# A change to a kernel

A Trainium2 kernel in Tile for eight cores. Each change is traced through the code before it is run; then its result is given, and at the end why.

## The inputs

From the reference program:

~~~python
D_MODEL = 2048
BATCH = 1
SEQ = 512
DEPTH = 1
CHUNK = 64
MIX_WIDTH = D_MODEL
SSM_WIDTH = MIX_WIDTH // 2
POOL_WIDTH = MIX_WIDTH - SSM_WIDTH
SSM_GROUP = 16
SSM_GROUPS = SSM_WIDTH // SSM_GROUP
SSM_STATE = 64
POOL_WINDOWS = (2, 4, 8, 16)
POOL_GROUPS = len(POOL_WINDOWS)
POOL_GROUP = POOL_WIDTH // POOL_GROUPS
D_FF = ((8 * D_MODEL // 3 + 255) // 256) * 256
EPS = 1e-6
DT_MIN = 1e-3
DT_MAX = 1e-1
kernel_name = "hybrid_s5_multiscale_pool_block"
_drawn_inputs = setup_float32
def setup_float32(seed: int = 0) -> dict:
    key = jax.random.key(0)
    ks = jax.random.split(key, 24)
    f32 = jnp.float32
    nrm = lambda k, shape, s: jax.random.normal(k, shape, f32) * s
    gain = lambda k, shape: 1.0 + 0.02 * jax.random.normal(k, shape, f32)
    G, P, H = SSM_GROUPS, SSM_STATE, SSM_GROUP
    lam_im0 = jnp.pi * jnp.arange(P, dtype=f32)
    return {
        "x": jax.random.normal(ks[0], (BATCH, SEQ, D_MODEL), f32),
        "norm_mix": gain(ks[1], (DEPTH, D_MODEL)),
        "w_in": nrm(ks[2], (DEPTH, D_MODEL, MIX_WIDTH), D_MODEL ** -0.5),
        "lambda_re": -0.5 + 0.01 * jax.random.normal(ks[3], (DEPTH, G, P), f32),
        "lambda_im": lam_im0 + 0.01 * jax.random.normal(ks[4], (DEPTH, G, P), f32),
        "log_step": jax.random.uniform(ks[5], (DEPTH, G), f32, math.log(DT_MIN), math.log(DT_MAX)),
        "b_re": nrm(ks[6], (DEPTH, G, P, H), (2.0 * H) ** -0.5),
        "b_im": nrm(ks[7], (DEPTH, G, P, H), (2.0 * H) ** -0.5),
        "c_re": nrm(ks[8], (DEPTH, G, H, P), (2.0 * P) ** -0.5),
        "c_im": nrm(ks[9], (DEPTH, G, H, P), (2.0 * P) ** -0.5),
        "d_skip": nrm(ks[10], (DEPTH, G, H), 1.0),
        "w_glu": nrm(ks[11], (DEPTH, SSM_WIDTH, SSM_WIDTH), SSM_WIDTH ** -0.5),
        "b_glu": nrm(ks[12], (DEPTH, SSM_WIDTH), 0.01),
        "w_pool": nrm(ks[13], (DEPTH, POOL_GROUPS, POOL_GROUP, POOL_GROUP), POOL_GROUP ** -0.5),
        "b_pool": nrm(ks[14], (DEPTH, POOL_GROUPS, POOL_GROUP), 0.01),
        "pool_scale": gain(ks[15], (DEPTH, POOL_WIDTH)),
        "w_out": nrm(ks[16], (DEPTH, MIX_WIDTH, D_MODEL), MIX_WIDTH ** -0.5),
        "norm_ffn": gain(ks[17], (DEPTH, D_MODEL)),
        "w_gate": nrm(ks[18], (DEPTH, D_MODEL, D_FF), D_MODEL ** -0.5),
        "w_up": nrm(ks[19], (DEPTH, D_MODEL, D_FF), D_MODEL ** -0.5),
        "w_down": nrm(ks[20], (DEPTH, D_FF, D_MODEL), D_FF ** -0.5),
        "norm_final": gain(ks[21], (D_MODEL,)),
    }
def setup_float32(seed=0):
    import zlib
    import numpy as np
    out = dict(_drawn_inputs(seed))
    spreads = {}
    factors = {'norm_mix': 4.434,
     'lambda_re': 64.0,
     'lambda_im': 31.0,
     'log_step': 31.904,
     'b_re': 43.608,
     'b_im': 44.04,
     'c_re': 43.84,
     'c_im': 43.552,
     'b_glu': 186.409,
     'b_pool': 8.0,
     'pool_scale': 5.025,
     'norm_ffn': 12.511,
     'norm_final': 21.157}
    for name, (base, spread) in spreads.items():
        noise = np.random.default_rng([zlib.crc32(name.encode()), seed]).standard_normal(out[name].shape)
        drawn = base * np.exp(spread * noise) if base else spread * noise
        out[name] = __import__('jax').numpy.asarray(drawn.astype(out[name].dtype))
    for name, factor in factors.items():
        out[name] = (out[name] * factor).astype(out[name].dtype)
    return out
def setup_inputs():
    return {k: jnp.asarray(v).astype(jnp.bfloat16) for k, v in setup_float32(0).items()}
~~~

## The kernel

This version passes the check below.

~~~python
from contextlib import ExitStack
import ml_dtypes
import numpy as np
import concourse.bass as bass
from concourse import mybir
F32 = mybir.dt.float32
BF = mybir.dt.bfloat16
ALU = mybir.AluOpType
ACT = mybir.ActivationFunctionType
AX = ("core_a", "core_b", "hbm")
NCH = 64
T = 8
L = 512
D = 2048
DFF = 704
EPS = 1e-6
TWO_PI = 6.283185307179586
C1 = 6.28125
C2 = float(np.float32(0.0019350051879882812))
C3 = TWO_PI - C1 - C2
MAGIC = 12582912.0
def input_shard_spec():
    g = (None, AX)
    return {
        "x": (None, AX, None),
        "w_out": (None, None, AX),
        "w_glu": (None, None, AX),
        "b_glu": g,
        "lambda_re": g + (None,),
        "lambda_im": g + (None,),
        "log_step": g,
        "b_re": g + (None, None),
        "b_im": g + (None, None),
        "c_re": g + (None, None),
        "c_im": g + (None, None),
        "d_skip": g + (None,),
        "norm_ffn": g,
        "w_gate": (None, None, AX),
        "w_up": (None, None, AX),
        "w_down": (None, AX, None),
    }
def _consts():
    p = np.arange(128)
    f = {}
    f["ident"] = np.eye(128)
    f["halves"] = p[:, None] % 64 == p[None, :] % 64
    f["tok"] = p[:, None] % 64 == np.arange(64)[None, :]
    gp = p // 64
    f["gp"] = np.stack([gp == 0, gp == 1, -1.0 * (gp == 0), -1.0 * (gp == 1)], 1)
    cg = (p // 16) % 2
    f["cg"] = np.stack([cg == 0, cg == 1], 1)
    f["mult"] = np.tile(np.concatenate([np.arange(8), 8.0 * np.arange(NCH), np.arange(9)]), (128, 1))
    f["sel"] = np.concatenate([(p[:, None] % 16 + 16 * h) == np.arange(32)[None, :] for h in range(2)], 1)
    f["bd"] = p[:, None] // 16 == p[None, :] // 16
    f["jsum"] = p[:, None] % 16 == p[None, :] % 16
    off, cols, n = {}, [], 0
    for k, v in f.items():
        off[k] = (n, n + v.shape[1])
        n += v.shape[1]
        cols.append(v.astype(np.float32))
    fc = np.concatenate(cols, 1).astype(ml_dtypes.bfloat16)
    band = np.zeros((8, 128, 176), ml_dtypes.bfloat16)
    for r in range(8):
        w = (2, 4, 8, 16)[r // 2]
        d = np.arange(144)[None, :] - p[:, None]
        full = np.where((d >= 0) & (d < w), 1.0 / w, 0.0) - (d == 0)
        band[r, :, 0:144] = full
        cnt = np.minimum(np.arange(1, 17), w)[None, :]
        first = np.where((d[:, :16] >= 0) & (d[:, :16] < w), 1.0 / cnt, 0.0) - (d[:, :16] == 0)
        hi = first.astype(ml_dtypes.bfloat16)
        band[r, :, 144:160] = hi
        band[r, :, 160:176] = first - hi.astype(np.float64)
    return fc, off, band.reshape(1024, 176)
def kernel(tc, ins, outs):
    nc = tc.nc
    mul, add, sub = ALU.mult, ALU.add, ALU.subtract
    fc_np, off, band_np = _consts()
    fc_d = nc.inline_tensor(fc_np, name="c_bf")
    band_d = nc.inline_tensor(band_np, name="c_band")
    V, G, S, P, TE = nc.vector, nc.gpsimd, nc.sync, nc.scalar, nc.tensor
    pools = {}
    def open_pool(name, kind="sbuf", **kw):
        es = ExitStack()
        p = es.enter_context((tc.sbuf_pool if kind == "sbuf" else tc.psum_pool)(name=name, bufs=1, **kw))
        pools[name] = p
        return p, es
    KEEP = set("sq wg wu w5 hT00 hT01 hT10 hT11 ho st_own st ff rff xr gfin fc vA vB ones mhalf ones_bf sts rt drt jsf".split())
    PA = set("xo xT_own0 xT_own1 xT0 xT1 xg0 xg1 w_in Zr0 Zi0 Zr1 Zi1 junk zm01 zm02 zm03 zm04 zm11 zm12 zm13 zm14 cnr cni bnr bni c20 c21 em chp chr chw smp smr smw vec vecb nmx".split())
    PB = set("wd part0 part1 part2 part3 recv0 recv1 recv2 recv3 yo0 yo1 yo2 yo3 fin0 fin1 fin2 fin3".split())
    PC = set("pl_own pl0 pl1 g_own gT0 gT1 y_own0 y_own1 yT0 yT1 t1 t2 zin z t3 t4 h320 h321 hg0 hg1 hb sg0 sg1".split())
    def t(name, shape, dt=F32, **kw):
        pool = "sb" if name in KEEP else "pa" if name in PA else "pb" if name in PB else "pc" if name in PC else "mid" if "ps2" not in pools else "pb"
        return pools[pool].tile(shape, dt, name=name, **kw)
    sb, es_sb = open_pool("sb")
    mid, es_mid = open_pool("mid")
    pa, es_pa = open_pool("pa")
    manual = ExitStack()
    manual.enter_context(tc.manual_schedule(engines={mybir.EngineType.SP, mybir.EngineType.PE, mybir.EngineType.DVE, mybir.EngineType.Activation, mybir.EngineType.Pool}))
    ones = t("ones", [128, 128])
    V.memset(ones[:], 1.0)
    mhalf = t("mhalf", [128, 4])
    V.memset(mhalf[:], -0.5)
    ones_bf = t("ones_bf", [128, 1], BF)
    V.memset(ones_bf[:], 1.0)
    xo = t("xo", [128, 1024], BF)
    for h, q in ((0, S), (1, P)):
        q.dma_start(out=xo[64 * h:64 * h + 64, :], in_=ins["x"][0, :, 1024 * h:1024 * h + 1024])
    fc = t("fc", [128, fc_np.shape[1]], BF)
    G.dma_start(out=fc[:, 0:407], in_=fc_d[:, 0:407])
    nmx = t("nmx", [16, 128], BF)
    P.dma_start(out=nmx[:], in_=ins["norm_mix"][0].rearrange("(k p) -> k p", p=128))
    vec = t("vec", [12, 128], BF)
    ls = t("ls", [4, 2], BF)
    P.dma_start(out=ls[:], in_=ins["log_step"][0].rearrange("(q g) -> q g", g=2))
    G.dma_start(out=vec[4:8, :], in_=ins["lambda_re"][0].rearrange("(q g) p -> q (g p)", g=2))
    G.dma_start(out=vec[8:12, :], in_=ins["lambda_im"][0].rearrange("(q g) p -> q (g p)", g=2))
    warm = t("warm", [128, 1])
    P.activation(warm[:], ones[:, 0:1], ACT.Exp)
    vecb = t("vecb", [20, 128], BF)
    G.dma_start(out=vecb[0:8, :], in_=ins["b_pool"][0].rearrange("k (e p) -> (k e) p", p=128))
    G.dma_start(out=vecb[8:16, :], in_=ins["pool_scale"][0].rearrange("(k p) -> k p", p=128))
    G.dma_start(out=vecb[16:18, :], in_=ins["norm_ffn"][0].rearrange("(k p) -> k p", p=128))
    G.dma_start(out=vecb[18:19, :], in_=ins["b_glu"][:, :])
    G.dma_start(out=vecb[19:20, :], in_=ins["d_skip"][0].rearrange("g h -> (g h)").unsqueeze(0))
    pid = S.partition_id()
    w_in = t("w_in", [128, 16, 2, 128], BF)
    wsrc = ins["w_in"][0].rearrange("(k p) n -> p k n", p=128)
    S.dma_start(out=w_in[:, :, 0, :], in_=wsrc[:, :, bass.ds(pid * 128, 128)])
    cf = {k: fc[:, a:b] for k, (a, b) in off.items()}
    ident, sel = cf["ident"], cf["sel"]
    cn = [t("cnr", [128, 64], BF), t("cni", [128, 64], BF)]
    bn = [t("bnr", [128, 4, 16], BF), t("bni", [128, 4, 16], BF)]
    for i, nm in enumerate(("re", "im")):
        S.dma_start(out=bn[i][:], in_=ins["b_" + nm][0].rearrange("(q g) p h -> (g p) q h", g=2))
    for i, nm in enumerate(("re", "im")):
        S.dma_start(out=cn[i][:], in_=ins["c_" + nm][0].rearrange("g h p -> (g h) p"))
    S.dma_start(out=fc[:, 407:], in_=fc_d[:, 407:])
    wv_load = S.dma_start(out=w_in[:, :, 1, :], in_=wsrc[:, :, bass.ds(pid * 128 + 1024, 128)])
    band = t("band", [128, 176], BF)
    S.dma_start(out=band[:], in_=band_d[bass.ds(pid * 128, 128), :])
    wp = t("wp", [128, 8, 256], BF)
    S.dma_start(out=wp[:], in_=ins["w_pool"][0].rearrange("k (e p) d -> p (k e) d", p=128))
    w_out = t("w_out", [128, 16, 256], BF)
    S.dma_start(out=w_out[:, 8:16], in_=ins["w_out"][0, 1024:2048].rearrange("(k p) n -> p k n", p=128))
    w_glu = t("w_glu", [128, 8, 128], BF)
    S.dma_start(out=w_glu[:], in_=ins["w_glu"][0].rearrange("(k p) n -> p k n", p=128))
    S.dma_start(out=w_out[:, 0:8], in_=ins["w_out"][0, 0:1024].rearrange("(k p) n -> p k n", p=128))
    wg = t("wg", [128, 16, DFF], BF)
    wu = t("wu", [128, 16, DFF], BF)
    w5 = t("w5", [128, 16, 128], BF)
    chain, depth = [], [4]
    def wload(out, in_):
        d = S.dma_start(out=out, in_=in_)
        if len(chain) >= depth[0]:
            tc.add_manual_dep(d.ins, chain[-depth[0]].ins.name, mybir.DependencyInfo(mybir.DependencyClass.Sync, mybir.DependencyReason.DATA), reason="pace")
        chain.append(d)
        return d
    def wsub(nm):
        return ins[nm][0].rearrange("(R e p) n -> p R e n", p=128, e=2)
    def pieces(c0, c1):
        return [(w[:].rearrange("p (R e) n -> p R e n", e=2)[:, R:R + 2, e, c0:c1], wsub(nm)[:, R:R + 2, e, c0:c1]) for e in range(2) for R in range(0, 8, 2) for w, nm in ((wg, "w_gate"), (wu, "w_up"))]
    block = pieces(0, 384)
    for p_ in block[:7]:
        wload(*p_)
    xT_own = [t(f"xT_own{i}", [128, 512], BF) for i in range(2)]
    xT = [t(f"xT{i}", [128, 8, 512], BF) for i in range(2)]
    xr = t("xr", [128, 8, 2, 64], BF)
    hT = [[t(f"hT{i}{k}", [128, 8, 256], BF) for k in range(2)] for i in range(2)]
    ho = t("ho", [128, 8, 8, 16], BF)
    st_own, st = t("st_own", [128, 4]), t("st", [128, 8, 4])
    state = {}
    def collective(shared, n):
        es = ExitStack()
        state["cc"] = es.enter_context(tc.collective(replica_groups=[list(range(8))], shared_outs=[x[:] for x in shared], sems=n))
        state["sems"] = list(state["cc"].sems)
        return es
    def send(dst, src, **kw):
        cc, sem = state["cc"], state["sems"].pop(0)
        inc = cc.remote_dma_broadcast_einops(dst, src, remote_sem=sem, **kw)
        cc.wait_inc(sem, inc, acquire=[dst])
    AGP = "R p f -> S p R f"
    ps, es_ps = open_pool("ps1", "psum")
    cc1 = collective([xT[0], xT[1], xr], 3)
    def r(shape, dt=F32, name="r"):
        return ps.tile(shape, dt, name=name, tag="r", bufs=2)
    def h2(shape, dt=F32, name="h2"):
        return ps.tile(shape, dt, name=name, tag="h2", bufs=2)
    gpf = t("gpf", [128, 6])
    V.tensor_copy(gpf[:, 0:4], cf["gp"])
    V.tensor_copy(gpf[:, 4:6], cf["cg"])
    rho = t("rho", [128, 2, 4, NCH])
    G.memset(rho[:, :, :, 0:1], 0.0)
    junk = t("junk", [128, 1024], BF)
    ssx = t("ssx", [128, 2])
    P.activation(junk[:, 0:512], xo[:, 0:512], ACT.Square, scale=float(D) ** -0.5, accum_out=ssx[:, 0:1])
    halves = t("halves", [128, 128])
    V.tensor_copy(halves[:], cf["halves"])
    V.scalar_tensor_tensor(junk[:, 512:1024], xo[:, 512:1024], 1.0 / D, xo[:, 512:1024], mul, mul, accum_out=ssx[:, 1:2])
    gps = h2([128, 16], BF)
    TE.transpose(gps[:], nmx[:], ident[0:16, 0:16])
    tps = []
    def flip(i):
        tp = r([128, 4, 128], BF)
        for kk in range(4):
            TE.transpose(tp[:, kk, :], xo[:, 512 * i + 128 * kk:512 * i + 128 * kk + 128], ident)
        tps.append(tp[:].rearrange("p k (h t) -> p k h t", h=2))
    flip(0)
    pss = h2([128, 512])
    TE.matmul(pss[:, 0:2], halves[:], ssx[:], start=True, stop=True)
    flip(1)
    gm = t("gm", [128, 16])
    V.tensor_copy(gm[:], gps[:])
    V.tensor_copy(vec[0:4, :].rearrange("q (g p) -> q g p", g=2), ls[:].unsqueeze(2).to_broadcast([4, 2, 64]))
    ms = t("ms", [128, 1])
    pss1 = t("pss1", [128, 1])
    V.tensor_copy(pss1[:], pss[:, 1:2])
    V.scalar_tensor_tensor(ms[:], pss[:, 0:1], EPS, pss1[:], add, add)
    r64 = t("r64", [128, 1])
    G.tensor_tensor(r64[:], ms[:], mhalf[:, 0:1], ALU.pow)
    xraw = t("xraw", [128, 16, 64], BF)
    xg = [t(f"xg{i}", [128, 4, 2, 64]) for i in range(2)]
    gmv = gm[:].rearrange("p (h i k) -> p i k h", h=2, i=2)
    def gained(i):
        V.tensor_tensor(xg[i][:], tps[i], gmv[:, i].unsqueeze(3).to_broadcast([128, 4, 2, 64]), mul)
        P.copy(xraw[:].rearrange("p (h i k) t -> p i k h t", h=2, i=2)[:, i], tps[i])
    gained(0)
    vps = h2([128, 12], BF)
    TE.transpose(vps[:], vec[:], ident[0:12, 0:12])
    dr = t("dr", [128, 64])
    V.tensor_scalar(dr[:], cf["tok"], r64[:], 0.5, mul, mul)
    vA = t("vA", [128, 12])
    V.tensor_copy(vA[:], vps[:])
    lam_r, lam_i = vA[:, 4:8], vA[:, 8:12]
    step = t("step", [128, 4])
    P.activation(step[:], vA[:, 0:4], ACT.Exp)
    lq, l2, inv = t("lq", [128, 4]), t("l2", [128, 4]), t("inv", [128, 4])
    are, th = t("are", [128, 4]), t("th", [128, 4])
    a0, _ = off["mult"]
    em = t("em", [128, 4, 9])
    n0, fr = t("n0", [128, 4]), t("fr", [128, 4])
    def chain1():
        V.tensor_tensor(lq[:], lam_r, lam_r, mul)
        V.tensor_tensor(l2[:], lam_i, lam_i, mul)
        V.tensor_tensor(th[:], lam_i, step[:], mul)
        V.tensor_tensor(are[:], lam_r, step[:], mul)
        V.tensor_scalar(n0[:], th[:], 1.0 / TWO_PI, MAGIC, mul, add)
        V.tensor_tensor(em[:], are[:].unsqueeze(2).to_broadcast([128, 4, 9]), fc[:, a0 + 72:a0 + 81].unsqueeze(1).to_broadcast([128, 4, 9]), mul)
        P.activation(em[:], em[:], ACT.Exp)
    def chain2():
        V.tensor_scalar(n0[:], n0[:], -MAGIC, None, add)
        V.tensor_tensor(lq[:], lq[:], l2[:], add)
        V.scalar_tensor_tensor(fr[:], n0[:], -C1, th[:], mul, add)
        V.reciprocal(inv[:], lq[:])
        V.scalar_tensor_tensor(fr[:], n0[:], -C2, fr[:], mul, add)
    def trig_args(nm, n, mcol, meanwhile=None):
        fl, rn, w = (t(nm + x, [128, 2, 4, n]) for x in "prw")
        V.scalar_tensor_tensor(fl[:, 0], fr[:].unsqueeze(2).to_broadcast([128, 4, n]), 1.0 / TWO_PI, fc[:, mcol:mcol + n].unsqueeze(1).to_broadcast([128, 4, n]), mul, mul)
        if meanwhile:
            meanwhile()
        V.tensor_scalar(fl[:, 1], fl[:, 0], 0.25, None, add)
        V.tensor_scalar(rn[:], fl[:], MAGIC, -MAGIC, add, add)
        V.tensor_tensor(w[:], fl[:], rn[:], sub)
        return w
    def trig_vals(nm, n, w):
        o = t(nm + "o", [128, 2, 4, n])
        P.activation(o[:], w[:], ACT.Sin, scale=6.283185)
        return o
    chain1()
    prx = h2([128, 512])
    TE.matmul(prx[:, 0:64], ones[:], dr[:], start=True, stop=True)
    wsc = ps.tile([128, 4, 512], F32, name="wsc", tag="psB")
    for _ in range(11):
        TE.matmul(wsc[:, 0], ident, xo[:, 0:512], start=True, stop=True)
    rbc = prx[:, 0:64].unsqueeze(1).to_broadcast([128, 8, 64])
    def scaled(i):
        xs = V.tensor_tensor(xT_own[i][:].rearrange("p (k t) -> p k t", t=64), xg[i][:].rearrange("p k h t -> p (k h) t"), rbc, mul)
        send(xT[i][:], xT_own[i][:], repeat=AGP)
        return xs
    scaled(0)
    chain2()
    sm = trig_args("sm", 8, a0, lambda: V.tensor_tensor(xg[1][:], tps[1], gmv[:, 1].unsqueeze(3).to_broadcast([128, 4, 2, 64]), mul))
    scs = trig_vals("sm", 8, sm)
    P.copy(xraw[:].rearrange("p (h i k) t -> p i k h t", h=2, i=2)[:, 1], tps[1])
    xs = scaled(1)
    send(xr[:], xraw[:].rearrange("d (S m) t -> d S m t", m=2), rearrange="R d S m t -> S d R m t")
    tc.add_manual_dep(wv_load.ins, xs.ins.name, mybir.DependencyInfo(mybir.DependencyClass.Sync, mybir.DependencyReason.DATA), reason="pace")
    pr, pi = t("pr", [128, 4, 8]), t("pi", [128, 4, 8])
    V.tensor_tensor(pr[:], em[:, :, 0:8], scs[:, 1], mul)
    V.tensor_tensor(pi[:], em[:, :, 0:8], scs[:, 0], mul)
    M = [t("Mr", [128, 4, 2]), t("Mi", [128, 4, 2])]
    nr = t("nr", [128, 4])
    qa = [t(f"qa{i}", [128, 4]) for i in range(4)]
    V.tensor_scalar(nr[:], pr[:, :, 1], -1.0, None, add)
    V.tensor_tensor(qa[1][:], pi[:, :, 1], lam_i, mul)
    V.tensor_tensor(qa[2][:], pi[:, :, 1], lam_r, mul)
    V.tensor_tensor(qa[0][:], nr[:], lam_r, mul)
    V.tensor_tensor(qa[3][:], nr[:], lam_i, mul)
    V.tensor_tensor(qa[0][:], qa[0][:], qa[1][:], add)
    V.tensor_tensor(qa[2][:], qa[2][:], qa[3][:], sub)
    V.tensor_tensor(M[0][:, :, 0], qa[0][:], inv[:], mul)
    V.tensor_tensor(M[1][:, :, 0], qa[2][:], inv[:], mul)
    Yc, CT = [t("Yr", [128, 4, 16]), t("Yi", [128, 4, 16])], []
    G.tensor_copy(M[0][:, :, 1], pr[:, :, 1])
    G.tensor_copy(M[1][:, :, 1], pi[:, :, 1])
    ZM = [[t(f"ZM{i}{k}", [128, 8, 4, 2, 16], BF) for k in range(2)] for i in range(2)]
    def cmul(E1, E2, out_r, out_i, ar, ai, br, bi, shape, nm):
        p1, p2, p3, p4 = (t(nm + x, shape) for x in "1234")
        if E1 is E2:
            E1.tensor_tensor(p1[:], ar, br, mul)
            E1.tensor_tensor(p2[:], ai, bi, mul)
            E1.tensor_tensor(out_r, p1[:], p2[:], sub)
            E1.tensor_tensor(p3[:], ar, bi, mul)
            E1.tensor_tensor(p4[:], ai, br, mul)
            E1.tensor_tensor(out_i, p3[:], p4[:], add)
            return
        E2.tensor_tensor(p3[:], ar, bi, mul)
        E1.tensor_tensor(p1[:], ar, br, mul)
        E1.tensor_tensor(p2[:], ai, bi, mul)
        E2.tensor_tensor(p4[:], ai, br, mul)
        E1.tensor_tensor(out_r, p1[:], p2[:], sub)
        E2.tensor_tensor(out_i, p3[:], p4[:], add)
    def zpart(E_, k, yv, masked):
        X = [t(f"Xr{k}", [128, 4, 16]), t(f"Xi{k}", [128, 4, 16])]
        Z = [t(f"Zr{k}", [128, 8, 4, 16], BF), t(f"Zi{k}", [128, 8, 4, 16], BF)]
        mb = [m[:, :, k].unsqueeze(2).to_broadcast([128, 4, 16]) for m in M]
        cmul(E_, E_, X[0][:], X[1][:], mb[0], mb[1], yv[0], yv[1], [128, 4, 16], f"xm{k}")
        pb = [p_[:].rearrange("p q l -> p l q").unsqueeze(3).to_broadcast([128, 8, 4, 16]) for p_ in (pr, pi)]
        xq = [x[:].unsqueeze(1).to_broadcast([128, 8, 4, 16]) for x in X]
        cmul(E_, G, Z[0][:], Z[1][:], pb[0], pb[1], xq[0], xq[1], [128, 8, 4, 16], f"zm{k}")
        def split(i):
            for gp in range(2):
                m = gpf[:, gp + (2 if (i and k) else 0):][:, 0:1]
                masked(ZM[i][k][:, :, :, gp, :].rearrange("p l q h -> p (l q) h"), Z[i][:].rearrange("p l q c -> p (l q) c"), m)
        if E_ is V:
            split(0)
            split(1)
        return split
    vbp = r([128, 20], BF)
    TE.transpose(vbp[:], vecb[:], ident[0:20, 0:20])
    vB = t("vB", [128, 20])
    V.tensor_copy(vB[:], vbp[:])
    bpool, pscale, gffn, bglu, dsk = vB[:, 0:8], vB[:, 8:16], vB[:, 16:18], vB[:, 18:19], vB[:, 19:20]
    c2s = [t(f"c2{i}", [128, 2, 64], BF) for i in range(2)]
    for i, c2 in enumerate(c2s):
        for gp in range(2):
            P.activation(c2[:, gp], cn[i][:], ACT.Copy, scale=gpf[:, 4 + gp:5 + gp])
    zpart(V, 0, [bn[0][:], bn[1][:]], lambda o, x, m: V.tensor_scalar(o, x, m, None, mul))
    chw = trig_args("ch", NCH, a0 + 8)
    def flip_c():
        for ci, c2 in enumerate(c2s):
            cps = r([128, 128], BF)
            TE.transpose(cps[:], c2[:].rearrange("p g s -> p (g s)"), ident)
            ct = t(f"CT{ci}", [128, 128], BF)
            P.activation(ct[:], cps[:], ACT.Copy, scale=1.0 if ci == 0 else -1.0)
            CT.append(ct)
    def xk(i, kk, h):
        return xT[i][:].rearrange("p R (k h t) -> p R k h t", k=4, h=2)[:, :, kk, h, :]
    order = [(i, kk, h) for i in range(2) for kk in range(4) for h in range(2)]
    u = t("u", [128, 512], BF)
    pu = h2([128, 512])
    for n, (i, kk, h) in enumerate(order):
        if n == 8:
            flip_c()
        TE.matmul(pu[:], w_in[:, 8 * h + 4 * i + kk, 0, :], xk(i, kk, h), start=(n == 0), stop=(n == 15))
    P.copy(u[:], pu[:])
    WT = t("WT", [128, 2, 8, 128], BF)
    for i in range(2):
        wps = r([128, 8, 128], BF)
        for l in range(8):
            TE.transpose(wps[:, l, :], ZM[i][0][:, l].rearrange("p q g h -> p (q g h)"), ident)
        P.copy(WT[:, i], wps[:])
    cho = trig_vals("ch", NCH, chw)
    sinc, cosc = cho[:, 0], cho[:, 1]
    Kb = t("Kb", [128, 8, 128], BF)
    bdb = cf["bd"].unsqueeze(1).to_broadcast([128, 4, 128])
    for hf in range(2):
        kps = h2([128, 4, 128])
        for l in range(4):
            for i in range(2):
                TE.matmul(kps[:, l, :], ZM[i][0][:, 4 * hf + l].rearrange("p q g h -> p (q g h)"), CT[i][:], start=(i == 0), stop=(i == 1))
        if hf == 0:
            k0 = t("k0", [128, 128])
            V.tensor_tensor(k0[:], kps[:, 0, :], cf["bd"], mul)
            V.scalar_tensor_tensor(Kb[:, 0, :], ident, dsk, k0[:], mul, add)
            V.tensor_tensor(Kb[:, 1:4], kps[:, 1:4], bdb[:, 0:3], mul)
        else:
            V.tensor_tensor(Kb[:, 4:8], kps[:], bdb, mul)
    P.copy(rho[:, :, :, 1:NCH], em[:, :, 8:9].unsqueeze(1).to_broadcast([128, 2, 4, NCH - 1]))
    psB = ps.tile([128, 4, 512], F32, name="psB", tag="psB")
    u8 = u[:].rearrange("p (c s) -> p c s", s=T)
    for s_ in range(8):
        for i in range(2):
            for q in range(4):
                TE.matmul(psB[:, q, 64 * i:64 * i + 64], WT[32 * q:32 * q + 32, i, 7 - s_, :], u8[32 * q:32 * q + 32, :, s_], start=(s_ == 0 and i == 0), stop=(s_ == 7 and i == 1), tile_position=(32 * q, 0), skip_group_check=True)
    P.activation(warm[:], ones[:, 0:1], ACT.Gelu)
    for i in range(2):
        cv = CT[i][:].rearrange("p (q g h) -> p q g h", q=4, g=2)
        G.tensor_tensor(Yc[i][:], cv[:, :, 0], cv[:, :, 1], add)
    G.tensor_scalar(Yc[1][:], Yc[1][:], -1.0, None, mul)
    split1 = zpart(G, 1, [Yc[0][:], Yc[1][:]], lambda o, x, m: P.activation(o, x, ACT.Copy, scale=m))
    split1(0)
    pv = h2([128, 512])
    for n, (i, kk, h) in enumerate(order):
        TE.matmul(pv[:], w_in[:, 8 * h + 4 * i + kk, 1, :], xk(i, kk, h), start=(n == 0), stop=(n == 15))
    vT = t("vT", [128, 512], BF)
    P.copy(vT[:], pv[:])
    yps = h2([128, 64, 8])
    def lags(ls):
        for l in ls:
            TE.matmul(yps[:, :, l:8], Kb[:, l, :], u8[:, :, 0:8 - l], start=(l == 0), stop=False, skip_group_check=True)
    lags(range(4))
    vtp = r([128, 4, 128], BF)
    for a in range(4):
        TE.transpose(vtp[:, a, :], vT[:, 128 * a:128 * a + 128], ident)
    lags(range(4, 8))
    v_sb = t("v_sb", [128, 4, 128], BF)
    P.copy(v_sb[:], vtp[:])
    split1(1)
    cc1.close()
    es_pa.close()
    es_pc = open_pool("pc", reuse_waits="tile")[1]
    pl_own, pl = t("pl_own", [128, 512], BF), [t(f"pl{i}", [128, 8, 256], BF) for i in range(2)]
    g_own = t("g_own", [128, 512], BF)
    gT = [t(f"gT{i}", [128, 8, 256], BF) for i in range(2)]
    y_own = [t(f"y_own{i}", [128, 256], BF) for i in range(2)]
    yT = [t(f"yT{i}", [128, 8, 256], BF) for i in range(2)]
    hg = [t(f"hg{i}", [128, 2, 256], BF) for i in range(2)]
    hb = t("hb", [128, 2, 512], BF)
    cc2 = collective([*pl, *gT, *yT, *hT[0], *hT[1], ho], 11)
    bri = psB[:, :, 0:128].rearrange("p q (i c) -> p i q c", i=2)
    cb = cosc.unsqueeze(1).to_broadcast([128, 2, 4, NCH])
    sbb = sinc.unsqueeze(1).to_broadcast([128, 2, 4, NCH])
    t1, t2 = t("t1", [128, 2, 4, NCH]), t("t2", [128, 2, 4, NCH])
    for i in range(2):
        V.tensor_tensor(t1[:, i], bri[:, i], cosc, mul)
        V.tensor_tensor(t2[:, i], bri[:, i], sinc, mul)
    zin = t("zin", [128, 2, 4, NCH])
    V.tensor_tensor(zin[:, 0], t1[:, 0], t2[:, 1], add)
    V.tensor_tensor(zin[:, 1], t1[:, 1], t2[:, 0], sub)
    z = t("z", [128, 2, 4, NCH])
    V.tensor_tensor_scan(z[:].rearrange("p i q c -> p (i q c)"), rho[:].rearrange("p i q c -> p (i q c)"), zin[:].rearrange("p i q c -> p (i q c)"), 0.0, mul, add)
    t3, t4 = t("t3", [128, 2, 4, NCH]), t("t4", [128, 2, 4, NCH])
    V.tensor_tensor(t3[:], z[:], cb, mul)
    V.tensor_tensor(t4[:], z[:], sbb, mul)
    Sx = [t("Sr", [128, 4, NCH], BF), t("Si", [128, 4, NCH], BF)]
    V.tensor_tensor(Sx[0][:], t3[:, 0], t4[:, 1], sub)
    V.tensor_tensor(Sx[1][:], t3[:, 1], t4[:, 0], add)
    pp = r([128, 512])
    TE.matmul(pp[:, 0:16], v_sb[:, 0, :], band[:, 144:160], start=True, stop=False, skip_group_check=True)
    TE.matmul(pp[:, 0:16], v_sb[:, 0, :], band[:, 160:176], start=False, stop=False, skip_group_check=True)
    TE.matmul(pp[:, 16:144], v_sb[:, 0, :], band[:, 16:144], start=False, stop=False, skip_group_check=True)
    for a in range(1, 4):
        n = min(144, 512 - 128 * a)
        TE.matmul(pp[:, 128 * a:128 * a + n], v_sb[:, a, :], band[:, 0:n], start=False, stop=(a == 3), skip_group_check=True)
    V.tensor_copy(pl_own[:], pp[:])
    def send_pool(hf):
        send(pl[hf][:], pl_own[:, 256 * hf:256 * hf + 256], repeat=AGP)
    send_pool(0)
    for tt in range(8):
        for i in range(2):
            for q in range(4):
                TE.matmul(yps[32 * q:32 * q + 32, 1:64, tt], ZM[i][1][:, tt, q].rearrange("p g h -> p (g h)"), Sx[i][:, q, 0:63], start=False, stop=(tt == 7 and i == 1), tile_position=(0, 32 * q), skip_group_check=True)
    yf = yps[:].rearrange("p c s -> p (c s)")
    for hf in range(2):
        P.activation(g_own[:, 256 * hf:256 * hf + 256], yf[:, 256 * hf:256 * hf + 256], ACT.Gelu)
        send(gT[hf][:], g_own[:, 256 * hf:256 * hf + 256], repeat=AGP)
    wpT = t("wpT", [128, 4, 2, 256], BF)
    def flip_pool(k, dt_):
        tp = r([128, 256], BF)
        for ct in range(2):
            TE.transpose(tp[:, 128 * ct:128 * ct + 128], wp[:, 2 * k + ct, 128 * dt_:128 * dt_ + 128], ident)
        if dt_:
            P.activation(wpT[:, k, dt_], tp[:], ACT.Copy, scale=pscale[:, 2 * k + dt_:2 * k + dt_ + 1])
        else:
            V.tensor_scalar(wpT[:, k, dt_], tp[:], pscale[:, 2 * k + dt_:2 * k + dt_ + 1], None, mul)
    for k in range(8):
        flip_pool(k // 2, k % 2)
    wf = t("wf", [128, 8, 256], BF)
    for k in range(4):
        fp = r([128, 2, 256])
        for ct in range(2):
            for dt_ in range(2):
                TE.matmul(fp[:, ct], wpT[:, k, dt_, 128 * ct:128 * ct + 128], w_out[:, 8 + 2 * k + dt_, :], start=(dt_ == 0 and ct == 0), stop=(dt_ == 1), skip_group_check=True)
        V.tensor_copy(wf[:, 2 * k:2 * k + 2], fp[:])
    bs = t("bs", [128, 8], BF)
    G.tensor_tensor(bs[:], bpool, pscale, mul)
    bp = r([128, 512])
    for kt in range(2):
        for k in range(8):
            TE.matmul(bp[:, kt:kt + 1], w_out[:, 8 + k, 128 * kt:128 * kt + 128], bs[:, k:k + 1], start=(k == 0), stop=(k == 7))
    bpo = t("bpo", [128, 2])
    V.tensor_copy(bpo[:], bp[:, 0:2])
    def hpool(hf):
        for kt in range(2):
            for k in range(8):
                TE.matmul(H[hf][kt][:], wf[:, k, 128 * kt:128 * kt + 128], pl[hf][:, k, :], start=(k == 0), stop=False, skip_group_check=True)
    H = [[h2([128, 256], name=f"H0{kt}") for kt in range(2)], None]
    ylast = []
    def glu(hf):
        pg = r([128, 256])
        for k in range(8):
            TE.matmul(pg[:], w_glu[:, k, :], gT[hf][:, k, :], start=(k == 0), stop=(k == 7))
        sg = t(f"sg{hf}", [128, 256])
        P.activation(sg[:], pg[:], ACT.Sigmoid, bias=bglu)
        yl = V.tensor_tensor(y_own[hf][:], sg[:], g_own[:, 256 * hf:256 * hf + 256], mul)
        send(yT[hf][:], y_own[hf][:], repeat=AGP)
        ylast.append(yl)
    send_pool(1)
    glu(0)
    glu(1)
    for n, p_ in enumerate(block[7:12]):
        d = wload(*p_)
        if n == 0:
            tc.add_manual_dep(d.ins, ylast[-1].ins.name, mybir.DependencyInfo(mybir.DependencyClass.Sync, mybir.DependencyReason.DATA), reason="pace")
    hpool(0)
    h32 = [t(f"h32{i}", [128, 2, 256]) for i in range(2)]
    sq = t("sq", [128, 2, 512], BF)
    for hf in range(2):
        if hf:
            H[1] = [r([128, 256], name=f"H1{kt}") for kt in range(2)]
            hpool(1)
        ts_ = slice(256 * hf, 256 * hf + 256)
        for kt in range(2):
            for k in range(8):
                TE.matmul(H[hf][kt][:], w_out[:, k, 128 * kt:128 * kt + 128], yT[hf][:, k, :], start=False, stop=(k == 7), skip_group_check=True)
            V.scalar_tensor_tensor(h32[hf][:, kt].rearrange("p (R t) -> p R t", t=64), H[hf][kt][:].rearrange("p (R t) -> p R t", t=64), bpo[:, kt:kt + 1], xr[:].rearrange("p R k t -> p k R t")[:, kt, 4 * hf:4 * hf + 4], add, add)
            hgi = V.tensor_scalar(hg[hf][:, kt], h32[hf][:, kt], gffn[:, kt:kt + 1], None, mul)
            send(hT[hf][kt][:], hg[hf][:, kt], repeat=AGP)
            hlast = hgi
            G.tensor_copy(hb[:, kt, ts_], h32[hf][:, kt])
            P.activation(sq[:, kt, ts_], h32[hf][:, kt], ACT.Square)
    send(ho[:], hb[:].rearrange("d k (a S p) -> d (k a) S p", a=4, S=8), rearrange="R d m S p -> S d R m p")
    cc2.close()
    es_ps.close()
    es_pc.close()
    es_mid.close()
    ps, es_ps = open_pool("ps2", "psum", reuse_waits="tile")
    es_pb = open_pool("pb", reuse_waits="tile")[1]
    depth[0] = 6
    for n, p_ in enumerate(block[12:] + pieces(384, DFF)):
        d = wload(*p_)
        if n == 0:
            tc.add_manual_dep(d.ins, hlast.ins.name, mybir.DependencyInfo(mybir.DependencyClass.Sync, mybir.DependencyReason.DATA), reason="pace")
    gfin = t("gfin", [128, 256], BF)
    for b in range(8):
        S.dma_start(out=gfin[16 * b:16 * b + 16, :], in_=ins["norm_final"][256 * b:256 * b + 256].unsqueeze(0).to_broadcast([16, 256]))
    wd = t("wd", [128, 6, D], BF)
    for k in range(5):
        wload(wd[:, k], ins["w_down"][0, 128 * k:128 * k + 128])
    wload(wd[0:64, 5], ins["w_down"][0, 640:704])
    G.memset(wd[64:128, 5], 0.0)
    part = [t(f"part{a}", [128, D], BF) for a in range(4)]
    recv = [t(f"recv{a}", [128, D], BF) for a in range(4)]
    yo = [t(f"yo{a}", [128, 256], BF) for a in range(4)]
    fin = [t(f"fin{a}", [128, 8, 256], BF) for a in range(4)]
    hop = t("hop", [128, 8, 8, 32], BF)
    G.memset(hop[:], 0.0)
    cc3 = collective([st, *recv, *fin], 10)
    def f(shape, dt=F32):
        return ps.tile(shape, dt, name="f", tag="f", bufs=6)
    ff = t("ff", [128, 6, 512], BF)
    G.memset(ff[64:128, 5], 0.0)
    rff = t("rff", [128, 512])
    def products(hf, groups, hooks=None):
        tiles, step = {}, 0
        for js in groups:
            tiles.update({j: f([128, 2, 256]) for j in js})
            for kt in range(2):
                for R in range(8):
                    if hooks and step in hooks:
                        hooks[step]()
                    step += 1
                    k = 2 * R + kt
                    st_, sp_ = (kt == 0 and R == 0), (kt == 1 and R == 7)
                    rhs = hT[hf][kt][:, R, :]
                    for j in js:
                        for e, w in ((0, wg), (1, wu)):
                            if j < 5:
                                TE.matmul(tiles[j][:, e], w[:, k, 128 * j:128 * j + 128], rhs, start=st_ and e == 0, stop=sp_, skip_group_check=True)
                            elif e == 0:
                                TE.matmul(tiles[j][:, 0], w5[:, k, :], rhs, start=st_, stop=sp_, skip_group_check=True)
        return tiles
    def gated(hf, tiles):
        ts_ = slice(256 * hf, 256 * hf + 256)
        for j in tiles:
            n = 128 if j < 5 else 64
            gp_ = tiles[j][0:n, 0]
            up_ = tiles[j][:, 1] if j < 5 else tiles[j][64:128, 0]
            gs = pools["pb"].tile([128, 256], F32, name="gs", bufs=3)
            us = pools["pb"].tile([128, 256], F32, name="us", bufs=3)
            sl = pools["pb"].tile([128, 256], F32, name="sl", bufs=3)
            V.tensor_tensor(gs[0:n], gp_, rff[0:n, ts_], mul)
            P.activation(sl[0:n], gs[0:n], ACT.Silu)
            V.tensor_tensor(us[0:n], up_, rff[128 - n:128, ts_], mul)
            G.tensor_tensor(ff[0:n, j, ts_], sl[0:n], us[0:n], mul)
    drt = t("drt", [128, 4, 128])
    def stats():
        stp = f([128, 512])
        for a in range(4):
            for kt in range(2):
                TE.matmul(stp[:, a:a + 1], sq[:, kt, 128 * a:128 * a + 128], ones_bf[:], start=(kt == 0), stop=(kt == 1))
        V.tensor_copy(st_own[:], stp[:, 0:4])
        send(st[:], st_own[:], repeat=AGP)
        sts, rt = t("sts", [128, 4]), t("rt", [128, 4])
        V.tensor_reduce(sts[:], st[:].rearrange("p R a -> p a R"), mybir.AxisListType.X, add)
        V.tensor_scalar(sts[:], sts[:], 1.0 / D, EPS, mul, add)
        G.tensor_tensor(rt[:], sts[:], mhalf[:], ALU.pow)
        V.tensor_tensor(drt[:], cf["ident"].unsqueeze(1).to_broadcast([128, 4, 128]), rt[:].unsqueeze(2).to_broadcast([128, 4, 128]), mul)
    def spread():
        rps = ps.tile([128, 512], F32, name="m", tag="m", bufs=2)
        TE.matmul(rps[:], ones[:], drt[:].rearrange("p a t -> p (a t)"), start=True, stop=True)
        V.tensor_copy(rff[:], rps[:])
        gated(0, first)
        for e, w in ((0, wg), (1, wu)):
            V.tensor_copy(w5[:, :, 64 * e:64 * e + 64], w[:, :, 640:704])
    first = products(0, [(0, 1, 2)], {4: stats})
    gated(0, products(0, [(3, 4), (5,)], {4: spread}))
    gated(1, products(1, [(0, 1, 2)]))
    for h in range(2):
        G.tensor_copy(hop[:].rearrange("d (j h) m c -> d h j m c", h=2)[:, h, :, :, 16 * h:16 * h + 16], ho[:].rearrange("d (j h) m c -> d h j m c", h=2)[:, h])
    gated(1, products(1, [(3, 4, 5)]))
    jsf = t("jsf", [128, 128])
    V.tensor_copy(jsf[:], cf["jsum"])
    yas, sss = {}, {}
    def down(a, j):
        pd = f([128, 512])
        for k in range(6):
            TE.matmul(pd[:], ff[:, k, 128 * a:128 * a + 128], wd[:, k, 512 * j:512 * j + 512], start=(k == 0), stop=(k == 5))
        o = 512 * j
        if a == 3 and j == 3:
            P.copy(part[a][:, o:o + 256], pd[:, 0:256])
            V.tensor_copy(part[a][:, o + 256:o + 512], pd[:, 256:512])
        elif j % 2:
            P.copy(part[a][:, o:o + 512], pd[:])
        else:
            V.tensor_copy(part[a][:, o:o + 512], pd[:])
        if a == 3 and j % 2:
            send(recv[a][:, 1024 * (j // 2):1024 * (j // 2) + 1024], part[a][:, 1024 * (j // 2):1024 * (j // 2) + 1024], rearrange="R (S p) f -> S (R p) f")
        elif j == 3:
            send(recv[a][:], part[a][:], rearrange="R (S p) f -> S (R p) f")
    def resid(a):
        ya = yas[a] = ps.tile([128, 256], F32, name="m", tag="m", bufs=2)
        for kt in range(2):
            for h in range(2):
                for j in range(4):
                    TE.matmul(ya[32 * j:32 * j + 32, 128 * kt:128 * kt + 128], hop[:, 2 * j + h, 4 * kt + a, :], ident, start=(kt == 0 and h == 0), stop=False, tile_position=(0, 32 * j), skip_group_check=True)
    def reduce(a):
        ya = yas[a]
        for h in range(2):
            for j in range(4):
                o = 512 * j + 256 * h
                TE.matmul(ya[32 * j:32 * j + 32, :], sel[:, 32 * h:32 * h + 32], recv[a][:, o:o + 256], start=False, stop=(h == 1), tile_position=(0, 32 * j), skip_group_check=True)
        jk = pools["pb"].tile([128, 256], BF, name="jk", bufs=2)
        ss = sss[a] = t(f"ss{a}", [128, 1])
        P.activation(jk[:], ya[:], ACT.Square, scale=float(D) ** -0.5, accum_out=ss[:])
    def final(a):
        ya = yas[a]
        sp = f([128, 512])
        TE.matmul(sp[:, 0:1], jsf[:], sss[a][:], start=True, stop=True)
        mf, rf = t(f"mf{a}", [128, 1]), t(f"rf{a}", [128, 1])
        V.tensor_scalar(mf[:], sp[:, 0:1], EPS, None, add)
        G.tensor_tensor(rf[:], mf[:], mhalf[:, 0:1], ALU.pow)
        V.scalar_tensor_tensor(yo[a][:], ya[:], rf[:], gfin[:], mul, mul)
        send(fin[a][:], yo[a][:], repeat=AGP)
        for b in range(8):
            q = P if a == 3 and b % 2 else S
            q.dma_start(out=outs[0][0, 128 * a:128 * a + 128, 256 * b:256 * b + 256].rearrange("(R p) n -> p R n", p=16), in_=fin[a][16 * b:16 * b + 16])
    resid(0)
    for a in range(4):
        for j in range(4):
            if j == 1 and a >= 2:
                final(a - 2)
            if j == 2 and a >= 1:
                resid(a)
            if j == 3 and a >= 1:
                reduce(a - 1)
            down(a, j)
    final(2)
    reduce(3)
    final(3)
    cc3.close()
    manual.close()
    es_pb.close()
    es_ps.close()
    es_sb.close()
~~~

## The check

Each version is built for the chip and then run in the instruction-level simulator with its race detector on. The run must end, and the outputs must be finite and agree with the reference within bounds. A version can fail by a data race, a semaphore race, a deadlock, NaN or inf, wrong values, a read of memory that it has not written, or a refusal by the build. The simulator fills memory that was never written with NaN and refuses most reads of bytes that still belong to an earlier tile. Tile gives a tile its slot at its first write; tiles of one tag take their slots in the order in which the code first writes them, while other ready work may be reordered; a deadlock over slots is found when the kernel is built.

## Change 1, to the kernel above

~~~diff
--- before.py
+++ after.py
@@ -134,12 +134,12 @@
         S.dma_start(out=bn[i][:], in_=ins["b_" + nm][0].rearrange("(q g) p h -> (g p) q h", g=2))
     for i, nm in enumerate(("re", "im")):
         S.dma_start(out=cn[i][:], in_=ins["c_" + nm][0].rearrange("g h p -> (g h) p"))
+    wp = t("wp", [128, 8, 256], BF)
+    S.dma_start(out=wp[:], in_=ins["w_pool"][0].rearrange("k (e p) d -> p (k e) d", p=128))
     S.dma_start(out=fc[:, 407:], in_=fc_d[:, 407:])
     wv_load = S.dma_start(out=w_in[:, :, 1, :], in_=wsrc[:, :, bass.ds(pid * 128 + 1024, 128)])
     band = t("band", [128, 176], BF)
     S.dma_start(out=band[:], in_=band_d[bass.ds(pid * 128, 128), :])
-    wp = t("wp", [128, 8, 256], BF)
-    S.dma_start(out=wp[:], in_=ins["w_pool"][0].rearrange("k (e p) d -> p (k e) d", p=128))
     w_out = t("w_out", [128, 16, 256], BF)
     S.dma_start(out=w_out[:, 8:16], in_=ins["w_out"][0, 1024:2048].rearrange("(k p) n -> p k n", p=128))
     w_glu = t("w_glu", [128, 8, 128], BF)
@@ -269,8 +269,13 @@
     prx = h2([128, 512])
     TE.matmul(prx[:, 0:64], ones[:], dr[:], start=True, stop=True)
     wsc = ps.tile([128, 4, 512], F32, name="wsc", tag="psB")
-    for _ in range(11):
-        TE.matmul(wsc[:, 0], ident, xo[:, 0:512], start=True, stop=True)
+    def warm_up(n):
+        for _ in range(n):
+            TE.matmul(wsc[:, 0], ident, xo[:, 0:512], start=True, stop=True)
+    warm_up(6)
+    vbp = h2([128, 20], BF)
+    TE.transpose(vbp[:], vecb[:], ident[0:20, 0:20])
+    warm_up(5)
     rbc = prx[:, 0:64].unsqueeze(1).to_broadcast([128, 8, 64])
     def scaled(i):
         xs = V.tensor_tensor(xT_own[i][:].rearrange("p (k t) -> p k t", t=64), xg[i][:].rearrange("p k h t -> p (k h) t"), rbc, mul)
@@ -281,6 +286,9 @@
     sm = trig_args("sm", 8, a0, lambda: V.tensor_tensor(xg[1][:], tps[1], gmv[:, 1].unsqueeze(3).to_broadcast([128, 4, 2, 64]), mul))
     scs = trig_vals("sm", 8, sm)
     P.copy(xraw[:].rearrange("p (h i k) t -> p i k h t", h=2, i=2)[:, 1], tps[1])
+    vB = t("vB", [128, 20])
+    P.copy(vB[:], vbp[:])
+    bpool, pscale, gffn, bglu, dsk = vB[:, 0:8], vB[:, 8:16], vB[:, 16:18], vB[:, 18:19], vB[:, 19:20]
     xs = scaled(1)
     send(xr[:], xraw[:].rearrange("d (S m) t -> d S m t", m=2), rearrange="R d S m t -> S d R m t")
     tc.add_manual_dep(wv_load.ins, xs.ins.name, mybir.DependencyInfo(mybir.DependencyClass.Sync, mybir.DependencyReason.DATA), reason="pace")
@@ -327,25 +335,18 @@
         pb = [p_[:].rearrange("p q l -> p l q").unsqueeze(3).to_broadcast([128, 8, 4, 16]) for p_ in (pr, pi)]
         xq = [x[:].unsqueeze(1).to_broadcast([128, 8, 4, 16]) for x in X]
         cmul(E_, G, Z[0][:], Z[1][:], pb[0], pb[1], xq[0], xq[1], [128, 8, 4, 16], f"zm{k}")
-        def split(i):
-            for gp in range(2):
+        def split(i, gps=(0, 1), masked=masked):
+            for gp in gps:
                 m = gpf[:, gp + (2 if (i and k) else 0):][:, 0:1]
                 masked(ZM[i][k][:, :, :, gp, :].rearrange("p l q h -> p (l q) h"), Z[i][:].rearrange("p l q c -> p (l q) c"), m)
         if E_ is V:
             split(0)
             split(1)
         return split
-    vbp = r([128, 20], BF)
-    TE.transpose(vbp[:], vecb[:], ident[0:20, 0:20])
-    vB = t("vB", [128, 20])
-    V.tensor_copy(vB[:], vbp[:])
-    bpool, pscale, gffn, bglu, dsk = vB[:, 0:8], vB[:, 8:16], vB[:, 16:18], vB[:, 18:19], vB[:, 19:20]
     c2s = [t(f"c2{i}", [128, 2, 64], BF) for i in range(2)]
     for i, c2 in enumerate(c2s):
         for gp in range(2):
             P.activation(c2[:, gp], cn[i][:], ACT.Copy, scale=gpf[:, 4 + gp:5 + gp])
-    zpart(V, 0, [bn[0][:], bn[1][:]], lambda o, x, m: V.tensor_scalar(o, x, m, None, mul))
-    chw = trig_args("ch", NCH, a0 + 8)
     def flip_c():
         for ci, c2 in enumerate(c2s):
             cps = r([128, 128], BF)
@@ -353,14 +354,27 @@
             ct = t(f"CT{ci}", [128, 128], BF)
             P.activation(ct[:], cps[:], ACT.Copy, scale=1.0 if ci == 0 else -1.0)
             CT.append(ct)
+    flip_c()
+    for i in range(2):
+        cv = CT[i][:].rearrange("p (q g h) -> p q g h", q=4, g=2)
+        G.tensor_tensor(Yc[i][:], cv[:, :, 0], cv[:, :, 1], add)
+    G.tensor_scalar(Yc[1][:], Yc[1][:], -1.0, None, mul)
+    zpart(V, 0, [bn[0][:], bn[1][:]], lambda o, x, m: V.tensor_scalar(o, x, m, None, mul))
+    chw = trig_args("ch", NCH, a0 + 8)
+    wpT = t("wpT", [128, 4, 2, 256], BF)
+    def flip_pool(k, dt_):
+        tp = r([128, 256], BF)
+        for ct in range(2):
+            TE.transpose(tp[:, 128 * ct:128 * ct + 128], wp[:, 2 * k + ct, 128 * dt_:128 * dt_ + 128], ident)
+        P.activation(wpT[:, k, dt_], tp[:], ACT.Copy, scale=pscale[:, 2 * k + dt_:2 * k + dt_ + 1])
     def xk(i, kk, h):
         return xT[i][:].rearrange("p R (k h t) -> p R k h t", k=4, h=2)[:, :, kk, h, :]
     order = [(i, kk, h) for i in range(2) for kk in range(4) for h in range(2)]
     u = t("u", [128, 512], BF)
     pu = h2([128, 512])
     for n, (i, kk, h) in enumerate(order):
-        if n == 8:
-            flip_c()
+        if 0 < n < 6:
+            flip_pool((n - 1) // 2, (n - 1) % 2)
         TE.matmul(pu[:], w_in[:, 8 * h + 4 * i + kk, 0, :], xk(i, kk, h), start=(n == 0), stop=(n == 15))
     P.copy(u[:], pu[:])
     WT = t("WT", [128, 2, 8, 128], BF)
@@ -393,10 +407,9 @@
             for q in range(4):
                 TE.matmul(psB[:, q, 64 * i:64 * i + 64], WT[32 * q:32 * q + 32, i, 7 - s_, :], u8[32 * q:32 * q + 32, :, s_], start=(s_ == 0 and i == 0), stop=(s_ == 7 and i == 1), tile_position=(32 * q, 0), skip_group_check=True)
     P.activation(warm[:], ones[:, 0:1], ACT.Gelu)
-    for i in range(2):
-        cv = CT[i][:].rearrange("p (q g h) -> p q g h", q=4, g=2)
-        G.tensor_tensor(Yc[i][:], cv[:, :, 0], cv[:, :, 1], add)
-    G.tensor_scalar(Yc[1][:], Yc[1][:], -1.0, None, mul)
+    for k in range(5, 8):
+        flip_pool(k // 2, k % 2)
+    spare = []
     split1 = zpart(G, 1, [Yc[0][:], Yc[1][:]], lambda o, x, m: P.activation(o, x, ACT.Copy, scale=m))
     split1(0)
     pv = h2([128, 512])
@@ -415,7 +428,8 @@
     lags(range(4, 8))
     v_sb = t("v_sb", [128, 4, 128], BF)
     P.copy(v_sb[:], vtp[:])
-    split1(1)
+    split1(1, (0,))
+    spare.append(lambda: split1(1, (1,), lambda o, x, m: V.tensor_scalar(o, x, m, None, mul)))
     cc1.close()
     es_pa.close()
     es_pc = open_pool("pc", reuse_waits="tile")[1]
@@ -445,6 +459,7 @@
     Sx = [t("Sr", [128, 4, NCH], BF), t("Si", [128, 4, NCH], BF)]
     V.tensor_tensor(Sx[0][:], t3[:, 0], t4[:, 1], sub)
     V.tensor_tensor(Sx[1][:], t3[:, 1], t4[:, 0], add)
+    spare[0]()
     pp = r([128, 512])
     TE.matmul(pp[:, 0:16], v_sb[:, 0, :], band[:, 144:160], start=True, stop=False, skip_group_check=True)
     TE.matmul(pp[:, 0:16], v_sb[:, 0, :], band[:, 160:176], start=False, stop=False, skip_group_check=True)
@@ -455,7 +470,6 @@
     V.tensor_copy(pl_own[:], pp[:])
     def send_pool(hf):
         send(pl[hf][:], pl_own[:, 256 * hf:256 * hf + 256], repeat=AGP)
-    send_pool(0)
     for tt in range(8):
         for i in range(2):
             for q in range(4):
@@ -464,17 +478,6 @@
     for hf in range(2):
         P.activation(g_own[:, 256 * hf:256 * hf + 256], yf[:, 256 * hf:256 * hf + 256], ACT.Gelu)
         send(gT[hf][:], g_own[:, 256 * hf:256 * hf + 256], repeat=AGP)
-    wpT = t("wpT", [128, 4, 2, 256], BF)
-    def flip_pool(k, dt_):
-        tp = r([128, 256], BF)
-        for ct in range(2):
-            TE.transpose(tp[:, 128 * ct:128 * ct + 128], wp[:, 2 * k + ct, 128 * dt_:128 * dt_ + 128], ident)
-        if dt_:
-            P.activation(wpT[:, k, dt_], tp[:], ACT.Copy, scale=pscale[:, 2 * k + dt_:2 * k + dt_ + 1])
-        else:
-            V.tensor_scalar(wpT[:, k, dt_], tp[:], pscale[:, 2 * k + dt_:2 * k + dt_ + 1], None, mul)
-    for k in range(8):
-        flip_pool(k // 2, k % 2)
     wf = t("wf", [128, 8, 256], BF)
     for k in range(4):
         fp = r([128, 2, 256])
@@ -505,13 +508,10 @@
         yl = V.tensor_tensor(y_own[hf][:], sg[:], g_own[:, 256 * hf:256 * hf + 256], mul)
         send(yT[hf][:], y_own[hf][:], repeat=AGP)
         ylast.append(yl)
+    send_pool(0)
+    glu(0)
     send_pool(1)
-    glu(0)
     glu(1)
-    for n, p_ in enumerate(block[7:12]):
-        d = wload(*p_)
-        if n == 0:
-            tc.add_manual_dep(d.ins, ylast[-1].ins.name, mybir.DependencyInfo(mybir.DependencyClass.Sync, mybir.DependencyReason.DATA), reason="pace")
     hpool(0)
     h32 = [t(f"h32{i}", [128, 2, 256]) for i in range(2)]
     sq = t("sq", [128, 2, 512], BF)
@@ -537,7 +537,7 @@
     ps, es_ps = open_pool("ps2", "psum", reuse_waits="tile")
     es_pb = open_pool("pb", reuse_waits="tile")[1]
     depth[0] = 6
-    for n, p_ in enumerate(block[12:] + pieces(384, DFF)):
+    for n, p_ in enumerate(block[7:] + pieces(384, DFF)):
         d = wload(*p_)
         if n == 0:
             tc.add_manual_dep(d.ins, hlast.ins.name, mybir.DependencyInfo(mybir.DependencyClass.Sync, mybir.DependencyReason.DATA), reason="pace")
~~~

### Trace

1. Hunks in the diff's order.
 - `wp` DMA moves earlier on SP.
 - 11 warm-up matmuls split 6+5; `vbp` goes from tag `r` to tag `h2`, between them.
 - `vB` copy moves to ACT, ahead of `scaled(1)`.
 - `split` gains `gps` and `masked` defaults; the old `vbp`/`vB` lines go.
 - `flip_c()` and the `Yc` ops move ahead of `zpart(V, 0, ...)`; `wpT`/`flip_pool` move up, all on ACT.
 - In the `pu` loop, `flip_c` at n=8 becomes `flip_pool` at n=1..5.
 - `flip_pool` 5..7 follows the `psB` matmuls; the old `Yc` block goes.
 - `split1(1)` becomes gp 0 only; gp 1 goes into `spare`.
 - `spare[0]()` runs after `Sx`.
 - `send_pool(0)` and `send_pool(1)` move; the old `wpT` block goes.
 - `block[7:12]` loads merge into the later load loop.

2. Tag `h2`, two slots. The new order is gps(0), pss(1), vps(0), prx(1), vbp(0), pu(1), kps(0), kps(1), pv(0), yps(1), H00(0), H01(1). `vbp` needs `vps` free, whose only reader is `V.tensor_copy(vA[:], vps[:])`, written earlier. `pu` needs `prx` free: both `scaled` calls precede it. The first `kps` needs `P.copy(vB[:], vbp[:])`, also earlier. `pv` and `yps` wait on the `Kb` readers of the two `kps` tiles, issued before. No cycle.

3. Tag `r`, two slots. tp0(0), tp1(1), cps0(0), cps1(1), five pool flips (0,1,0,1,0), wps0(1), wps1(0), three flips (1,0,1), vtp(0), pp(1). cps0 waits for `gained(0)`'s V multiply and ACT copy; cps1 for the `xg[1]` multiply inside `trig_args` and the `xraw` copy. All are issued earlier. Each flip in the `pu` loop waits for an ACT read two tiles back, and ACT reaches those reads before `P.copy(u[:], pu[:])`. PE at n=3 waits for the ACT copy of flip 0, which needs only `pscale`, `wp` and earlier work. This ends free of a loop.

4. Do the transposes break the open `pu` accumulation? The Trainium skill's PSUM page says that a 2-byte transpose clears the bits of its own bank. `r` and `h2` are different slots, so `pu`'s bank keeps its bits. The trips cover (0,0),(0,1),(1,0),(1,1),(2,0), then k=5,6,7 give (2,1),(3,0),(3,1): all eight slices of `wpT` are written before `wf`'s products.

5. Early readers. `vB` is written before `flip_pool` reads `pscale` and before `Kb` reads `dsk`. `CT` is written in `flip_c()` before GpSimd reads it; GpSimd touches only SBUF there. `c2s` precedes `flip_c()`. `P.copy(vB...)` reads PSUM on ACT into SBUF, legal. The `masked=masked` default takes `zpart`'s argument. ACT scale with a [128,1] operand is used as before.

6. Weight loads. `block` has 2*4*2 = 16 pieces. `block[:7]` plus `block[7:]` covers them once. At the first later load `len(chain)` is 7 and depth 6, so `chain[-6]` exists. The removed wait is the pace edge on `ylast`; `hlast` paces instead. Readers of `wg` and `wu` come in `products`, after the loads.

7. Sends. `cc2` still makes 11 in all: gT0, gT1, pl0, yT0, pl1, yT1, four hT, ho. Every core runs the same order, each takes its own semaphore by `pop(0)`, and no source of an earlier send depends on a later one. `hpool(0)` follows `send_pool(0)`. It closes.

8. The deferred split. `spare.append(lambda: split1(1, (1,), ...))` reads `Z[i][:]` with i=1, k=1, which is `Zi1`, and `gpf`. `gpf` is in no named set, so it lies in `mid`, still open. `Zi1` is listed in `PA = set("... Zr0 Zi0 Zr1 Zi1 ...")`, so it lives in pool `pa`. The target `ZM[1][1]` is in `mid`.

9. When does that read occur relative to the pool's life? The code runs `split1(1, (0,))`, `cc1.close()`, `es_pa.close()`, then `open_pool("pc", reuse_waits="tile")`, then the `t1`..`t4` writes, and only then `spare[0]()`. The call comes after `pa` is closed and its space is given to `pc`. In the passing text every `split1` call stood before `es_pa.close()`. Other values that outlive the close, such as `cho` for `cosc`/`sinc`, are kept out of `PA`; `xr` is in `KEEP`.

10. Could the bytes nevertheless survive? In bytes per partition, `pc` holds pl_own 1024, pl 8192, g_own 1024, gT 8192, y_own 1024, yT 8192, six scan tiles 12288, h32 4096, hg 2048, hb 2048, sg 2048: 50176. In `pa`, tiles first written before the k=1 ones sum to about 53900 (xT 16384, w_in 8192, zm0 8192, ch 6144 and the rest). A layout in first-write order from a common base would put `Zi1` past `pc`'s end. The printed lines fix no such layout, so survival of the bytes rests on placement alone.

11. Could release tracking save it instead? A release that counts all accessors would wait for the V read in `spare`. If a `pc` tile such as `t1`, written by V earlier in code order, overlaps `Zi1`, that wait would form a cycle. If the release is taken at the close, the read is of bytes no longer owned by `Zi1`. If nothing overlaps and the late reader is tolerated, values are right. The deciding lines of the pool close are not shown.

12. Remaining places. V's `spare` work sits between `Sx` and `V.tensor_copy(pl_own[:], pp[:])`; PE's `pp` does not depend on it, and the `yps` matmuls read `ZM[1][1]` after it. SP's `wp` load waits on no data, its tile being new in `mid`.

13. Weighing. Slots, sends and loads close. One fault stands: `split1(1, (1,), ...)` uses `Zi1` after `es_pa.close()`, when its storage has been handed on. The expected failure is a read of memory that is no longer that tile's; a slot deadlock or a builder refusal is a second possibility, and a pass is possible should the placement leave those bytes alone and the late read be accepted.

Verdict before the run: it reads memory that it has not written, or goes out of bounds (chance of passing: 36 in 100).

### Result

The version deadlocked.

~~~text
concourse.bass_interp.DeadlockException: Deadlock detected!
Core 0, ins I-594, BassTilePoolBoundary (release boundary of pool pa) from kernel.py::434 deadlocked waiting for instruction I-632, InstTensorScalarPtr from kernel.py::432 to complete in instruction I-594
Core 0, ins I-594, BassTilePoolBoundary (release boundary of pool pa) from kernel.py::434 deadlocked waiting for instruction I-1888, BassTileRelease from test.py::541 to start in instruction I-594
Core 0, ins I-595, BassTilePoolBoundary (alloc boundary of pool pc) from kernel.py::84 deadlocked waiting for instruction I-594, BassTilePoolBoundary (release boundary of pool pa) from kernel.py::434 to start in instruction I-595
Core 0, ins I-611, InstRemoteDMABroadcastHostgenTriggerAnt from kernel.py::174 deadlocked waiting for instruction I-595, BassTilePoolBoundary (alloc boundary of pool pc) from kernel.py::84 to complete in instruction I-611
Core 0, ins I-612, InstRegisterAlu from kernel.py::174 deadlocked waiting for instruction I-611, InstRemoteDMABroadcastHostgenTriggerAnt from kernel.py::174 to start in instruction I-612
Core 0, ins I-615, InstTensorTensor from kernel.py::449 deadlocked waiting for instruction I-595, BassTilePoolBoundary (alloc boundary of pool pc) from kernel.py::84 to complete in instruction I-615
Core 0, ins I-616, InstTensorTensor from kernel.py::450 deadlocked waiting for instruction I-595, BassTilePoolBoundary (alloc boundary of pool pc) from kernel.py::84 to complete in instruction I-616
Core 0, ins I-616, InstTensorTensor from kernel.py::450 deadlocked waiting for instruction I-615, InstTensorTensor from kernel.py::449 to start in instruction I-616
Core 0, ins I-617, InstTensorTensor from kernels/tile_own_8a5f
~~~

## Trying a fix

Steps 9 and 11 locate it: I-594, the `pa` release at 434, waits for I-632, the deferred `split1` of 432. I-615 and I-616 (449, 450) precede I-632 on Vector and wait for I-595, `pc`'s boundary, which waits for I-594. `Zi1` must outlive `pa`.

~~~diff
--- before.py
+++ after.py
@@ -86,5 +86,5 @@
         return p, es
     KEEP = set("sq wg wu w5 hT00 hT01 hT10 hT11 ho st_own st ff rff xr gfin fc vA vB ones mhalf ones_bf sts rt drt jsf".split())
-    PA = set("xo xT_own0 xT_own1 xT0 xT1 xg0 xg1 w_in Zr0 Zi0 Zr1 Zi1 junk zm01 zm02 zm03 zm04 zm11 zm12 zm13 zm14 cnr cni bnr bni c20 c21 em chp chr chw smp smr smw vec vecb nmx".split())
+    PA = set("xo xT_own0 xT_own1 xT0 xT1 xg0 xg1 w_in Zr0 Zi0 Zr1 junk zm01 zm02 zm03 zm04 zm11 zm12 zm13 zm14 cnr cni bnr bni c20 c21 em chp chr chw smp smr smw vec vecb nmx".split())
     PB = set("wd part0 part1 part2 part3 recv0 recv1 recv2 recv3 yo0 yo1 yo2 yo3 fin0 fin1 fin2 fin3".split())
     PC = set("pl_own pl0 pl1 g_own gT0 gT1 y_own0 y_own1 yT0 yT1 t1 t2 zin z t3 t4 h320 h321 hg0 hg1 hb sg0 sg1".split())
~~~

`Zi1` now falls to `mid`, open until after `cc2.close()`, so the release of `pa` no longer needs I-632 and the deferred split stays. Its 1024 bytes per partition leave `pa` and enter `mid`: the sum with `pa` is unchanged, and `pc` at 50176 bytes is smaller than `pa`. No other `pa` tile is read after the close. A fault hidden behind the deadlock, in the moved sends or slots, is the remaining risk. Chance of passing: 88 in 100.

The patched version passed the check.

The run confirms that the deadlock is gone, that no second fault lay behind it and that the moved sends and slots hold in the simulator; the patched version was not run on a chip. The patch cures the fault: the deferred split reads a live tile and stays where the change put it. It gives up 1024 bytes per partition, held until `mid` closes instead of `pa`. `Zr1` needs no move, since `split1(0)` precedes the close.

## Why change 1 failed

The deciding rule comes from the message: the release of `pa` waits even for an access to one of its tiles that is written after the close, and the opening of `pc` waits for that release as a whole; the message ties boundary to boundary and names no bytes. `manual_schedule` keeps Vector's written order, so the late read cannot overtake the writes of `t1` and `t2`. Before the change every `split1` call stood ahead of `es_pa.close()`.

On a chip. The build stops while the instructions are being ordered, so no program exists and nothing reaches a chip.

The trace in hindsight. Steps 8 and 9 found the right line and the right order. Step 11 lost the verdict: it made the cycle conditional on "If a `pc` tile such as `t1`, written by V earlier in code order, overlaps `Zi1`". That assumed the wait is per byte range. The message shows a wait of pool boundary on pool boundary, so step 10's placement sums decide nothing.

Step 13 then ranked a stale read first. For that, the release would have to come before the late read, whereas the release counts all accessors, as step 11's first branch supposed. With `t1` written ahead of `spare[0]()` on the same engine in manual order, that branch leads to a deadlock once `t1` has to wait for the opening of `pc`. The pass that step 13 left open, should the placement spare the bytes, falls for the same reason. The patched version passed with the pool of `Zi1` alone changed, which bears out that steps 8 and 9 had found the only tile at fault.

To carry over. When a change defers an instruction past the close of a pool, look up the pool of each operand; if a tile of the closed pool is still read or written, check whether the late access must come after an instruction that needs the pool opened in its place, be it through the order of its own engine or through a wait on another. The release then waits for the late access, the opening for the release, and the late access for the opening.
